# A change to a kernel

A Trainium2 kernel in raw Bass. Each change is traced through the code before it is run; then its result is given, and at the end why.

## The inputs

From the reference program:

~~~python
D_MODEL = 1024
BATCH = 1
SEQ = 256
DEPTH = 2
PLE_DIM = 256
ROPE_THETA = 500000.0
NORM_EPS = 1e-6
Q_BLOCK = 128
DA_HEADS = 4
DA_DQK = 64
DA_DV = 2 * DA_DQK
DA_ROT = DA_DQK // 4
SSD_HEADS = 8
SSD_HEADDIM = 64
SSD_DINNER = SSD_HEADS * SSD_HEADDIM
SSD_GROUPS = 2
SSD_DSTATE = 128
SSD_CONV = 4
SSD_CHUNK = 128
SSD_CONV_DIM = SSD_DINNER + 2 * SSD_GROUPS * SSD_DSTATE
GLA_HEADS = 4
GLA_DK = 64
GLA_DV = 128
GLA_GATE_RANK = 16
GLA_GATE_NORMALIZER = 16.0
GLA_CHUNK = 64
DA_WIDTH = DA_HEADS * DA_DV
GLA_WIDTH = GLA_HEADS * GLA_DV
MIX_WIDTH = DA_WIDTH + SSD_DINNER + GLA_WIDTH
D_FF = -(-8 * D_MODEL // (3 * 256)) * 256
IN_SIZES = (
    DA_HEADS * 2 * DA_DQK,
    DA_HEADS * 2 * DA_DQK,
    DA_WIDTH,
    SSD_DINNER,
    SSD_CONV_DIM,
    SSD_HEADS,
    GLA_HEADS * GLA_DK,
    GLA_HEADS * GLA_DK,
    GLA_WIDTH,
    GLA_WIDTH,
    GLA_GATE_RANK,
)
IN_COLS = sum(IN_SIZES)
IN_SPLITS = tuple(int(v) for v in np.cumsum(IN_SIZES)[:-1])
DEPTH_2 = 4
def setup_inputs(seed=0):
    out = dict(first_inputs(seed))
    for name, value in second_inputs(seed + 1).items():
        if name != "x":
            out[name + "_2"] = value
    return out
def setup_inputs(seed=0):
    import zlib
    import numpy as np
    out = dict(_drawn_inputs(seed))
    spreads = {}
    factors = {'da_q_norm': 5.793,
     'da_k_norm': 5.641,
     'da_lambda_q1': 4.074,
     'da_lambda_k2': 3.647,
     'da_sub_norm': 5.756,
     'ssd_conv_b': 2.928,
     'ssd_norm': 4.26,
     'gla_b_gate': 8.0,
     'gla_norm': 7.303,
     'ffn_norm': 3.312,
     'norm_gain_2': 7.431,
     'moba_qk_gain_2': 8.0,
     'swa_qk_gain_2': 8.0,
     'swa_sinks_2': 200.0}
    for name, (base, spread) in spreads.items():
        noise = np.random.default_rng([zlib.crc32(name.encode()), seed]).standard_normal(out[name].shape)
        drawn = base * np.exp(spread * noise) if base else spread * noise
        out[name] = __import__('jax').numpy.asarray(drawn.astype(out[name].dtype))
    for name, factor in factors.items():
        out[name] = (out[name] * factor).astype(out[name].dtype)
    return out
~~~

## The kernel

This version passes the check below. Parts that the changes do not touch are left out, as marked.

~~~python
import math
from contextlib import ExitStack
import numpy as np
import concourse.bass as bass
from concourse import mybir
F32 = mybir.dt.float32
F32R = mybir.dt.float32r
BF16 = mybir.dt.bfloat16
I32 = mybir.dt.int32
ALU = mybir.AluOpType
ACT = mybir.ActivationFunctionType
AX = mybir.AxisListType.X
P = 128
D = 1024
KT = D // P
S = 256
TT = S // P
FF = 2816
NF = FF // P
DEPTH = 2
DEPTH_2 = 4
# ... lines 22 to 27 left out
ADA_TILES = 6 * KT
TWO_PI_PARTS = (6.28125, 0.0019340515136718750, 1.2556659146e-06)
def constants():
# ... lines 31 to 33 left out
    ones = np.ones((P, P))
# ... lines 35 to 60 left out
    at, cols = {}, 0
    for name, a in parts.items():
        at[name] = (cols, cols + a.shape[1])
# ... lines 64 to 73 left out
SSD = dict.fromkeys("""ssd_conv ssd_u ssd_ln ssd_da ssd_act ssd_cum ssd_cumc ssd_xtok ssd_cb ssd_xe ssd_st
                       ssd_m ssd_stc ssd_y ssd_yg ssd_sq ssd_ss ssd_rs ssd_yn""".split(), 1) | dict(ssd_dif=2, ssd_dec=2)
GLA = dict.fromkeys("""gla_lr gla_pgk gla_u gla_ls gla_scan gla_ked gla_e gla_ev gla_dec gla_kee gla_tr gla_kt gla_att
                       gla_attm gla_states gla_st gla_o gla_sq gla_ss gla_rs gla_yn""".split(), 1)
# ... lines 78 to 84 stand in the diff
    if what == "down":
        return 3 * f + (4 if f < NF - 1 else 2) if isinstance(f, int) else 3 * f + 4
    if isinstance(f, int) and f == 0:
        return 0 if what == "gate" else 1
    return 3 * f - (1 if what == "gate" else 0)
def schedule():
    phases, at = [], {}
    def phase(kind, counts, **more):
        phases.append((kind, dict(at), more))
        for k, v in counts.items():
            at[k] = at.get(k, 0) + v
    def slots(base, uses):
        return {f"slot{base + n}": u for n, u in enumerate(uses)}
# ... lines 98 to 104 stand in the diff
            counts.update(w_high=2, **slots(SLOT_FF, [1, 1]))
        phase("norm", counts, split=split, **more)
    def attention(kind, n, **more):
# ... lines 108 to 122 stand in the diff
        attention("da", 4, layer=l)
        for g in range(2):
            phase("ssd", dict(SSD, **slots(SLOT_MIX, [1] * 8), **slots(SLOT_SMALL, [1])), layer=l, g=g)
        for g in range(2):
# ... lines 127 to 143 stand in the diff
def two_stacks(nc, a, table_dram, cols, out):
    phases = schedule()
    ctx = ExitStack()
    with ctx:
        ctx.enter_context(nc.allow_non_contiguous_dma(reason="small parameters"))
        def sb(name, shape, dt=F32):
            return ctx.enter_context(nc.sbuf_tensor(name, shape, dt))
        const = sb("const", [P, table_dram.shape[1]])
        xT = sb("xT", [P, KT, S])
        hT = sb("hT", [P, KT, S])
        sqT = sb("sqT", [P, KT, S])
        x_rows = sb("x_rows", [P, TT, D])
        p_rows = sb("p_rows", [P, TT, 256])
        wslot = sb("wslot", [P, SLOT_SMALL, D])
        wsmall = sb("wsmall", [P, 4, 256])
        pcol = sb("pcol", [P, 4, P])
        ada_bias = pcol[:, 2:4, :]
# ... lines 161 to 172 left out
        c_act = sb("c_act", [P, KT])
        mod = sb("mod", [P, DEPTH_2, ADA_TILES])
        mod_gain = sb("mod_gain", [P, DEPTH_2, 2, KT])
# ... lines 176 to 178 left out
        rs = sb("rs", [P, S])
        head_work = sb("head_work", [P, 5, 512])
        sq2, rs2, qkn, qkc, qk = (head_work[:, n, :] for n in range(5))
# ... lines 182 to 195 left out
        sink_now = sb("sink_now", [P, 2])
        y_sb = sb("y_sb", [P, 512])
# ... lines 198 to 203 stand in the diff
        cum = sb("cum", [P, 8])
        xe = sb("xe", [P, 4, 64])
# ... lines 206 to 215 left out
        h_hi = sb("h_hi", [P, KT, S], F32R)
        h_lo = sb("h_lo", [P, KT, S], F32R)
        w_hi = sb("w_hi", [P, PART_DOWN + 1, D], F32R)
# ... lines 219 to 225 stand in the diff
        bank = ctx.enter_context(nc.psum_tensor("bank", [P, 4, 512], F32))
        names = sorted({k for _, at, _ in phases for k in at if not k.startswith(("slot", "extra", "high", "unit_done"))})
        sem = {k: ctx.enter_context(nc.semaphore(k)) for k in names}
        slot_full = [ctx.enter_context(nc.semaphore(f"slot_full{n}")) for n in range(N_SLOTS)]
        slot_used = [ctx.enter_context(nc.semaphore(f"slot_used{n}")) for n in range(N_SLOTS)]
        slot_high = [ctx.enter_context(nc.semaphore(f"slot_high{n}")) for n in range(SLOT_FF)]
        unit_done = [ctx.enter_context(nc.semaphore(f"unit_done{n}")) for n in range(SLOT_FF)]
# ... lines 233 to 235 left out
        consts_ready = ctx.enter_context(nc.semaphore("consts_ready"))
# ... lines 237 to 246 left out
        def C(name, lo=0, hi=None):
            b, e = cols[name]
            return const[:, b + lo:(e if hi is None else b + hi)]
        def B(n, lo=0, hi=512):
            return bank[:, n, lo:hi]
# ... lines 252 to 274 left out
        loads = [
            (pos_i[:, :], a["positions"][0:1, :].broadcast_to([P, S])),
            (rows(0, 0, 16), a["attn_norm"].rearrange(tiles, p=P)),
            (rows(0, 16, 32), a["ffn_norm"].rearrange(tiles, p=P)),
            (rows(0, 32, 96), a["norm_gain_2"].rearrange("l n (t p) -> (l n t) p", p=P)),
            (rows(0, CONV_B, C_ROW), a["ssd_conv_b"].rearrange(tiles, p=P)),
# ... lines 281 to 302 left out
        block = ctx.enter_context(nc.Block())
        @block.sync
        def _(sp):
            def unit(w, row_tiles, col, width=P):
                return w[0:row_tiles * P, bass.ds(col, width)].rearrange("(k p) c -> p k c", p=P)
            def mix_slot(n):
                return wslot[:, n, :].rearrange("p (k c) -> p k c", k=KT)
            def load(n, dst, src, uses):
                sp.wait_ge(slot_used[n], uses)
                sp.dma_start(dst, src).then_inc(slot_full[n], 16)
# ... lines 313 to 316 left out
            for kind, at, ph in phases:
# ... lines 318 to 380 left out
                elif kind == "ffn":
                    wg, wu, wd = ffn_weights(ph)
                    ada = ph["ada"]
                    g_s, u_s, d_s = SLOT_FF, SLOT_FF + 1, SLOT_FF + 2
                    def ada_unit(n, col, need):
                        src = a["ada_w_2"][ada][2 * P * n:2 * P * n + 2 * P, bass.ds(col, ADA_BLOCK)]
                        load(SLOT_ADA + n, wslot[:, SLOT_ADA + n, :].rearrange("p (j c) -> p j c", j=2),
                             src.rearrange("(j p) c -> p j c", p=P), need)
# ... lines 389 to 398 left out
                    with sp.Fori(0, NF // 2 - 1) as i:
                        cols = [sp.snap((2 * i + b) * P + P) for b in range(2)]
                        rows = [sp.snap((2 * i + b) * P) for b in range(2)]
                        need = [sp.snap(2 * i + (base[n] + n % 2 + 1)) for n in range(6)]
# ... lines 403 to 411 left out
                    if ada is not None:
                        for n in range(ADA_SLOTS):
                            ada_unit(n, (ADA_BLOCKS - 1) * ADA_BLOCK, ADA_BLOCKS - 1 + u[SLOT_ADA + n] + 1)
                elif kind == "ple":
# ... lines 416 to 425 stand in the diff
            sp.dma_start(out[0].rearrange("(t p) d -> p t d", p=P), x_rows[:, :, :]).then_inc(stored, 16)
            sp.wait_ge(stored, 16)
        @block.tensor
        def _(pe):
            for n in range(N_SLOTS):
                pe.sem_inc(slot_used[n], 1)
            def wk(n, k):
                return wslot[:, n, P * k:P * k + P]
            def feature_tile(n, dst, uses, at=None):
                pe.wait_ge(slot_full[n], uses)
                for k in range(KT):
                    if at is not None:
                        pe.wait_ge(sem["h_ready"], at + k + 1)
                    mm = pe.matmul(dst, wk(n, k), hT[:, k, :], start=(k == 0), stop=(k == KT - 1))
                mm.then_inc(slot_used[n], 1)
                return mm
            def token_tiles(n, dst, uses):
                pe.wait_ge(slot_full[n], uses)
                for t in range(TT):
                    for k in range(KT):
                        mm = pe.matmul(dst(t), hT[:, k, P * t:P * t + P], wk(n, k), start=(k == 0), stop=(k == KT - 1))
                mm.then_inc(slot_used[n], 1)
            def three(dst, w, cols, hi, lo, start, stop):
# ... lines 449 to 454 stand in the diff
                pe.wait_ge(slot_used[n], ready)
                for k in range(KT):
                    if first is not None:
# ... lines 458 to 471 stand in the diff
                return mm
            def clear_acc():
# ... lines 474 to 476 left out
            def add_out(n, y, tiles=range(KT), free=True):
                for m in tiles:
                    mm = pe.matmul(acc[:, m, :], wk(n, m), y, start=False, stop=False, skip_group_check=True)
                if free:
                    mm.then_inc(slot_used[n], 1)
            pe.wait_ge(consts_ready, 1)
# ... lines 483 to 492 left out
            def attention(ph, at, first_h):
# ... lines 494 to 529 left out
                def values(i):
# ... lines 531 to 534 left out
                    pe.wait_ge(consts_ready, 1)
                    for hh in range(heads):
                        c = slice(width * hh, width * hh + width)
                        pe.matmul(bank[c, y_bank, 0:256], v_sb[:, 0, c], pt[:, hh, 0:256], start=True, stop=False)
                        mm = pe.matmul(bank[c, y_bank, 128:256], v_sb[:, 1, c], pt[:, hh, 256:384], start=False, stop=True)
# ... lines 540 to 549 stand in the diff
                def out_sums(i):
                    pe.wait_ge(sem["y_sq"], g("y_sq") + i + 1)
                    pe.matmul(B(2, 0, 256), C("ones"), ysq[:, 0:256], start=True, stop=True).then_inc(sem["y_ss"], 1)
                def out(i):
                    pe.wait_ge(slot_used[3], g("slot3") + i + 2)
                    pe.wait_ge(sem["y_ready"], g("y_ready") + i + 1)
                    split_out(PART_DOWN).then_inc(unit_done[3], 1)
# ... lines 557 to 596 left out
            for kind, at, ph in phases:
# ... lines 598 to 602 left out
                            pe.wait_ge(sem["squares"], g("squares") + k // 2 + 1)
                        mm = pe.matmul(B(0, 0, 256), C("ones"), sqT[:, k, :], start=(k == 0), stop=(k == KT - 1))
                    mm.then_inc(sem["sumsq"], 1)
# ... lines 606 to 662 left out
                elif kind == "gla":
# ... lines 664 to 692 left out
                    for c in range(3):
                        t, r = c // 2, slice(64 * (c % 2), 64 * (c % 2) + 64)
                        for hh in range(2):
                            d = slice(64 * hh, 64 * hh + 64)
                            dst = bank[d, 3, 0:P] if c == 1 else bank[d, 2, 256 + 64 * c:384 + 64 * c]
# ... lines 698 to 713 left out
                    pe.matmul(B(2), C("ones"), ysq[:, :], start=True, stop=True).then_inc(sem["gla_ss"], 1)
# ... lines 715 to 718 left out
                elif kind == "ffn":
                    ada = ph["ada"]
                    def up(f, b, first=False):
                        for n in range(2):
                            s = SLOT_FF + n
                            pe.wait_ge(slot_used[s], g(f"slot{s}") + f + 1)
                            for k in range(KT):
                                if first and n == 0:
                                    pe.wait_ge(sem["h_parts"], g("h_parts") - KT + k + 1)
# ... lines 728 to 730 left out
                    def down(f, b):
                        s = SLOT_FF + 2
                        pe.wait_ge(slot_used[s], g(f"slot{s}") + f + 2)
                        pe.wait_ge(sem["mid_ready"], g("mid_ready") + f + 1)
                        for m in range(KT):
# ... lines 736 to 752 stand in the diff
                    up(0, 0, first=True)
                    two_chunks(0, None)
                    with pe.Fori(1, NF // 2 - 1) as i:
# ... lines 756 to 767 stand in the diff
                    for kk in range(2):
                        for t in range(TT):
                            mm = pe.transpose(B(2, 256 * kk + P * t, 256 * kk + P * t + P), p_rows[:, t, P * kk:P * kk + P], ident)
                    mm.then_inc(sem["ple_t"], 1)
                    pe.wait_ge(sem["x_ready"], g("x_ready"))
                    pe.wait_ge(sem["ple_tc"], g("ple_tc") + 1)
# ... lines 774 to 780 stand in the diff
                                           stop=(k == KT - 1))
                        mm.then_inc(slot_used[s], 1)
                        s = SLOT_SMALL + 2 + b
                        pe.wait_ge(slot_full[s], 16 * (g(f"slot{s}") + i + 1))
                        for k in range(2):
# ... lines 786 to 793 stand in the diff
                elif kind == "store":
# ... lines 795 to 800 left out
        def _(act):
# ... lines 802 to 805 left out
            def copy(dst, src):
                return act.activation(dst, src, ACT.Copy)
# ... lines 808 to 828 left out
            act.activation(c_act[:, :], pcol[:, 0, C_ROW:SSD_G], ACT.Silu).then_inc(cact_ready, 1)
            act.wait_ge(x_turned, 1)
            load_p(0)
            def mix_high(n, part, loads):
# ... lines 833 to 839 stand in the diff
                mix_full = lambda n, i: unit_loads(at, att, n, i)
                heads = 1 if att == "da" else 2
                def whole(i, prior, more=True):
                    if i is not None:
                        act.wait_ge(unit_done[1], g("unit_done1") + i + 1)
                        if att == "sb":
                            copy(qk[:, :], B(0)).then_inc(sem["qk_ready"], 1)
                        else:
                            act.activation(sq2[:, :], B(0), ACT.Square).then_inc(sem["qk_sq"], 1)
                    if prior is not None:
                        for hh in range(heads):
# ... lines 851 to 853 left out
                            else:
                                act.wait_ge(sem["p_tr"], g("p_tr") + heads * prior + hh + 1)
                                copy(pt[:, hh, :], bank[:, 2 + hh, 0:384]).then_inc(sem["pt_ready"], 1)
# ... lines 857 to 859 left out
                    if prior is not None:
                        act.wait_ge(sem["pv_done"], g("pv_done") + prior + 1)
                        if att == "da":
                            act.activation(ysq[:, 0:256], B(1, 0, 256), ACT.Square).then_inc(sem["y_sq"], 1)
# ... lines 864 to 870 stand in the diff
                        inverse_root(rs[:, :], B(2, 0, 256), P).then_inc(sem["y_rs"], 1)
                    if i is not None and more:
                        for n in range(2):
                            mix_high(n, n, mix_full(n, i + 1))
                    if prior is not None and att == "da":
                        act.wait_ge(sem["y_whole"], g("y_whole") + prior + 1)
                        copy(y_hi[:, 0:256], y_sb[:, 0:256]).then_inc(sem["y_high"], 1)
                    if i is None:
                        return
                    for hh in range(2):
# ... lines 881 to 883 left out
                        else:
# ... lines 885 to 887 left out
                            if att == "swa":
                                act.activation(esink[:, 2 * hh:2 * hh + 2], nmx[:, 2 * hh:2 * hh + 2], ACT.Exp,
                                               bias=sink_now[:, hh:hh + 1])
# ... lines 891 to 898 stand in the diff
                whole(0, None)
# ... lines 900 to 903 left out
            def high(n, part, loads):
                act.wait_ge(slot_full[n], loads)
                copy(w_hi[:, part, :], wslot[:, n, :]).then_inc(sem["w_high"], 1)
            for kind, at, ph in phases:
                g = lambda k: at.get(k, 0)
# ... lines 909 to 915 stand in the diff
                            high(SLOT_FF + n, n, 16 * (g(f"slot{SLOT_FF + n}") + 1))
                    for q in range(4):
                        act.wait_ge(sem["x_ready"], g("x_ready") - 3 + q)
                        act.activation(sqT[:, 2 * q:2 * q + 2, :], xT[:, 2 * q:2 * q + 2, :], ACT.Square)\
                           .then_inc(sem["squares"], 1)
# ... lines 921 to 929 stand in the diff
                    act.wait_ge(sem["ssd_u"], g("ssd_u") + 1)
# ... lines 931 to 934 left out
                    act.activation(dts[:, 3, :], dts[:, 2, :], ACT.Ln, bias=1.0).then_inc(sem["ssd_ln"], 1)
                    act.wait_ge(sem["ssd_conv"], g("ssd_conv") + 1)
                    act.activation(xbc[:, :, :], conv[:, :, :], ACT.Silu)
                    act.wait_ge(slot_used[5], g("slot5") + 2)
# ... lines 939 to 991 left out
                elif kind == "ple":
                    act.wait_ge(sem["ple_t"], g("ple_t") + 1)
                    if ph["layer"] + 1 < DEPTH:
                        load_p(ph["layer"] + 1)
                    copy(qk[:, :], B(2)).then_inc(sem["ple_tc"], 1)
# ... lines 997 to 1003 stand in the diff
        @block.vector
        def _(dve):
            def stt(out, x, scalar, y, op0=ALU.mult, op1=ALU.mult):
                return dve.scalar_tensor_tensor(out=out, in0=x, scalar=scalar, in1=y, op0=op0, op1=op1)
            dve.memset(zero[:, :], 0.0)
            dve.memset(epst[:, :], EPS)
            dve.memset(attm[:, :, :], 0.0).then_inc(consts_ready, 1)
            dve.wait_ge(x_turned, 1)
            for q in range(4):
                dve.tensor_copy(xT[:, 2 * q:2 * q + 2, :], acc[:, 2 * q:2 * q + 2, :]).then_inc(sem["x_ready"], 1)
            dve.wait_ge(params_turned, 1)
            for n, r in enumerate((P, N_B, 96, 96)):
                last = dve.tensor_copy(pcol[:, n, 0:r], B(0, P * n, P * n + r))
# ... lines 1017 to 1056 left out
            def attention(ph, at):
# ... lines 1058 to 1100 left out
                def whole(i, prior, more=True):
# ... lines 1102 to 1115 left out
                    if att == "sb":
# ... lines 1117 to 1127 left out
                        for hh in range(2):
                            dve.wait_ge(sem["sb_log"], g("sb_log") + 2 * i + hh + 1)
                            dve.tensor_tensor(sm[:, hh, :], sm[:, hh, :], pr[:, hh, :], ALU.add)
# ... lines 1131 to 1138 stand in the diff
                    dve.tensor_tensor(two(qkc[:, :]), two(qkn[:, :]), per_tile(cos, 2), ALU.mult)
                    dve.wait_ge(sem["qk_rot"], g("qk_rot") + i + 1)
                    dve.tensor_tensor(two(qk[:, :]), two(B(0)), per_tile(sin, 2), ALU.mult)
                    dve.drain()
                    dve.tensor_tensor(qk[:, :], qk[:, :], qkc[:, :], ALU.add).then_inc(sem["qk_ready"], 1)
# ... lines 1144 to 1152 left out
                    for hh in range(2):
# ... lines 1154 to 1160 left out
                            dve.tensor_scalar(nmx[:, 2 * hh:2 * hh + 2], mx[:, 2 * hh:2 * hh + 2], sink_now[:, hh:hh + 1],
                                              -1.0, ALU.max, ALU.mult).then_inc(sem["negmax"], 1)
# ... lines 1163 to 1175 stand in the diff
            for kind, at, ph in phases:
                g = lambda k: at.get(k, 0)
                if kind == "norm":
# ... lines 1179 to 1207 stand in the diff
                    l, gr = ph["layer"], ph["g"]
                    tile_of = (2 * gr, 2 * gr + 1, 4 + gr, 6 + gr)
                    wcol = lambda w, j: pcol[:, 1, 32 * l + 8 * w + tile_of[j]:32 * l + 8 * w + tile_of[j] + 1]
                    for half in range(2):
                        dve.wait_ge(slot_used[1 + 2 * half], g(f"slot{1 + 2 * half}") + 2)
                        for w in range(3, -1, -1):
                            for j in (2 * half, 2 * half + 1):
                                src = B(half, 256 * (j % 2), 256 * (j % 2) + 256)
                                if w == 3:
                                    cb = CONV_B + 8 * l + tile_of[j]
                                    last = dve.tensor_scalar(conv[:, j, :], src, wcol(3, j), pcol[:, 0, cb:cb + 1], ALU.mult, ALU.add)
                                else:
                                    lag = 3 - w
                                    last = stt(conv[:, j, lag:S], src[:, 0:S - lag], wcol(w, j), conv[:, j, lag:S], ALU.mult, ALU.add)
# ... lines 1222 to 1288 left out
                elif kind == "gla":
# ... lines 1290 to 1313 left out
                    for r in (0, 64):
                        view = lambda ap: ap[r:r + 64].rearrange("p h (t s) -> p h t s", t=TT)[:, :, :, r:r + 64]
                        tri = C("tri64")[r:r + 64].unsqueeze(1).unsqueeze(1).broadcast_to([64, 2, TT, 64])
                        last = dve.tensor_tensor(view(attm[:, :, :]), view(bank[:, 0:2, 0:256]), tri, ALU.mult)
# ... lines 1318 to 1326 left out
                    two = lambda ap: ap.rearrange("p (a s) -> p a s", a=2)
# ... lines 1328 to 1330 left out
                elif kind == "add":
                    last, freed = ph["last"]
                    done = slot_used[int(last[4:])] if last[:4] == "slot" else \
                        unit_done[int(last[9:])] if last[:4] == "unit" else sem[last]
                    dve.wait_ge(done, g(last) + freed)
                    for q in range(4):
                        if ph["gate"] is None:
                            last = dve.tensor_tensor(xT[:, 2 * q:2 * q + 2, :], xT[:, 2 * q:2 * q + 2, :],
                                                     acc[:, 2 * q:2 * q + 2, :], ALU.add)
                        else:
                            l, part = ph["gate"]
                            for m in (2 * q, 2 * q + 1):
                                last = stt(xT[:, m, :], acc[:, m, :], mod[:, l, 8 * part + m:8 * part + m + 1], xT[:, m, :],
                                           ALU.mult, ALU.add)
# ... lines 1345 to 1370 stand in the diff
                            for n, what in enumerate(("gate", "up")):
                                low(SLOT_FF + n, 2 * (1 - b) + n, count + split_index(what, f + 1))
                        dve.wait_ge(sem["silu_ready"], g("silu_ready") + f + 1)
                        dve.tensor_tensor(mid[:, b, :], silu_g[:, b, :], B(b, 256, 512), ALU.mult).then_inc(sem["mid"], 1)
                        low(SLOT_FF + 2, PART_DOWN, count + split_index("down", f))
                        dve.wait_ge(sem["mid_high"], g("mid_high") + f + 1)
# ... lines 1377 to 1383 stand in the diff
                        for b in range(2):
# ... lines 1385 to 1398 stand in the diff
                            s = SLOT_SMALL + 2 + b
                            dve.wait_ge(slot_used[s], g(f"slot{s}") + i + 2)
                            dve.wait_ge(sem["ple_s"], 2 * i + (g("ple_s") + b + 1))
                            dve.tensor_tensor(sqT[:, bass.ds(2 * i + b, 1), :], silu_g[:, b:b + 1, :], bank[:, 2 * b + 1:2 * b + 2, 0:256],
                                              ALU.mult).then_inc(sem["ple_d"], 1)
                    dve.drain()
                    for q in range(4):
                        dve.tensor_tensor(xT[:, 2 * q:2 * q + 2, :], xT[:, 2 * q:2 * q + 2, :], sqT[:, 2 * q:2 * q + 2, :],
                                          ALU.add).then_inc(sem["x_ready"], 1)
                elif kind == "store":
                    dve.wait_ge(x_turned, 2)
                    for t in range(TT):
                        last = dve.tensor_copy(x_rows[:, t, :], acc[:, 4 * t:4 * t + 4, :].rearrange("p m s -> p (m s)"))
# ... lines 1412 to 1434 left out
~~~

## The check

Each version is built for the chip and then run in the instruction-level simulator with its race detector on. The run must end, and the outputs must be finite and agree with the reference within bounds. A version can fail by a data race, a semaphore race, a deadlock, NaN or inf, wrong values, a read of memory that it has not written, or a refusal by the build. The simulator fills memory that was never written with NaN and refuses most reads of bytes that still belong to an earlier tile.

## Change 1, to the kernel above

~~~diff
--- before.py
+++ after.py
@@ -78,7 +78,7 @@
 ADA_SLOTS = 4
 ADA_BLOCK = ADA_SLOTS * P
 ADA_BLOCKS = 6 * D // ADA_BLOCK
-SLOT_MIX, SLOT_ADA, SLOT_FF, SLOT_SMALL = 0, 4, 8, 11
+SLOT_MIX, SLOT_PLE, SLOT_ADA, SLOT_FF, SLOT_SMALL = 0, 2, 4, 8, 11
 N_SLOTS = 15
 PART_DOWN = 4
 def split_index(what, f):
@@ -98,7 +98,11 @@
     def split(uses):
         return {f"{k}{n}": u for n, u in enumerate(uses) for k in ("slot", "high", "unit_done")}
     def norm(split="", **more):
-        counts = dict(squares=4, sumsq=1, rstd=1, h_ready=KT)
+        counts = dict(squares=4, sumsq=1, rstd=1)
+        if split != "ffn" or more["stack"] == 1:
+            counts.update(h_ready=KT)
+        if more["gain"][0] == "two":
+            counts.update(h_scaled=KT)
         if split:
             counts.update(h_high=KT, h_parts=KT)
         if split == "ffn":
@@ -108,15 +112,19 @@
         counts = {k: v * n for k, v in KINDS[kind].items()}
         if kind == "swa":
             counts.update(extra1=n, extra2=n)
-        phase("att", dict(counts, **split([n] * 4)), att=kind, n=n, **more)
+        counts.update(split([n] * 4))
+        counts.update(high2=0, unit_done2=0)
+        phase("att", counts, att=kind, n=n, **more)
     def add(**more):
         phase("add", dict(x_ready=4), **more)
     def ffn(ada=None, **more):
         counts = dict(silu_ready=NF, mid=NF, mid_high=NF, mid_ready=NF, up_done=NF, down_done=NF,
                       w_high=3 * NF - 2, **slots(SLOT_FF, [NF - 1, NF - 1, NF]))
         if ada is not None:
-            counts.update(ada_sums=ADA_BLOCKS, **slots(SLOT_ADA, [ADA_BLOCKS] * ADA_SLOTS))
+            counts.update(ada_sums=ADA_BLOCKS, ada_stored=ADA_BLOCKS, **slots(SLOT_ADA, [ADA_BLOCKS] * ADA_SLOTS))
+        start = dict(at)
         phase("ffn", counts, ada=ada, **more)
+        return start
     phase("setup", dict(x_ready=4))
     for l in range(DEPTH):
         norm(gain=("attn", l), split="att", att="da")
@@ -127,17 +135,27 @@
             phase("gla", dict(GLA, **slots(SLOT_MIX, [1] * 8), **slots(SLOT_SMALL + 1, [1])), layer=l, g=g)
         add(gate=None, last=("slot7", 1))
         norm(gain=("ffn", l), split="ffn", layer=l, stack=1)
-        ffn(ada=l, layer=l, stack=1)
+        ada_at = ffn(ada=l, layer=l, stack=1)
         add(gate=None, last=("down_done", 0))
+        phase("ada_units", {}, ada=l, start=ada_at)
         phase("ple", dict(ple_t=1, ple_tc=1, ple_s=KT, ple_d=KT, x_ready=4,
-                          **slots(SLOT_SMALL + 2, [4] * 2), **slots(SLOT_MIX + 4, [4] * 2)), layer=l)
+                          **slots(SLOT_SMALL + 2, [4] * 2), **slots(SLOT_PLE, [4] * 2)), layer=l, start=ada_at)
+        phase("ada_end", {}, ada=l, start=ada_at)
+    ada_at = None
     for l in range(DEPTH_2):
         kind = ("sb", "moba", "swa")[l % 3]
         norm(gain=("two", l, 0), split="att", att=kind)
+        if ada_at:
+            phase("ada_units", {}, ada=l + 1, start=ada_at)
         attention(kind, 8, layer=l)
+        if ada_at:
+            phase("ada_end", {}, ada=l + 1, start=ada_at)
         add(gate=(l, 2), last=("unit_done3", 0))
         norm(gain=("two", l, 1), split="ffn", layer=l, stack=2)
-        ffn(ada=l + 2 if l + 2 < DEPTH_2 else None, layer=l, stack=2)
+        ada = l + 2 if l + 2 < DEPTH_2 else None
+        ada_at = ffn(ada=ada, layer=l, stack=2)
+        if ada is None:
+            ada_at = None
         add(gate=(l, 5), last=("down_done", 0))
     phase("store", dict())
     return phases
@@ -198,6 +216,7 @@
         y_hi = sb("y_hi", [P, 512], F32R)
         y_lo = sb("y_lo", [P, 512], F32R)
         ysq = sb("ysq", [P, 512])
+        ada_part, ada_rows = qkc, ysq
         conv, xbc = (x_rows[:, n, :].rearrange("p (j s) -> p j s", j=4) for n in range(2))
         z_sb = sb("z_sb", [P, 2, S])
         dts = sb("dts", [P, 8, 8])
@@ -219,7 +238,6 @@
         w_lo = sb("w_lo", [P, PART_DOWN + 1, D], F32R)
         attm = sb("attm", [P, 2, S])
         st_sb = pt[:, 0, :]
-        ada_part, ada_rows = qkc, qkn
         zero = sb("zero", [1, 512], BF16)
         epst = sb("epst", [P, 1])
         acc = ctx.enter_context(nc.psum_tensor("acc", [P, KT, S], F32))
@@ -416,10 +434,10 @@
                     l = ph["layer"]
                     with sp.Fori(0, KT // 2) as i:
                         col = [sp.snap((2 * i + b) * P) for b in range(2)]
-                        need = [sp.snap(i + u[SLOT_MIX + 4 + b] + 1) for b in range(2)]
+                        need = [sp.snap(i + u[SLOT_PLE + b] + 1) for b in range(2)]
                         sneed = [sp.snap(i + u[SLOT_SMALL + 2 + b] + 1) for b in range(2)]
                         for b in range(2):
-                            load(4 + b, mix_slot(4 + b), unit(a["ple_w_gate"][l], KT, col[b]), need[b])
+                            load(SLOT_PLE + b, mix_slot(SLOT_PLE + b), unit(a["ple_w_gate"][l], KT, col[b]), need[b])
                             load(SLOT_SMALL + 2 + b, wsmall[:, 2 + b, :].rearrange("p (k c) -> p k c", k=2),
                                  unit(a["ple_w_proj"][l], 2, col[b]), sneed[b])
             sp.wait_ge(rows_ready, 1)
@@ -449,6 +467,13 @@
                 pe.matmul(dst, w_hi[:, w, cols], hi, start=start, stop=False, skip_group_check=True)
                 pe.matmul(dst, w_hi[:, w, cols], lo, start=False, stop=False, skip_group_check=True)
                 return pe.matmul(dst, w_lo[:, w, cols], hi, start=False, stop=stop, skip_group_check=True)
+            def ada_sum(at, block):
+                s = SLOT_ADA + ADA_SLOTS - 1
+                pe.wait_ge(slot_used[s], at.get(f"slot{s}", 0) + block + 2)
+                pe.wait_ge(consts_ready, 1)
+                for m in range(ADA_SLOTS):
+                    mm = pe.matmul(B(3, m, m + 1), ada_rows[:, P * m:P * m + P], C("ones", 0, 1), start=True, stop=True)
+                mm.then_inc(sem["ada_sums"], 1)
             def k_cols(k):
                 return slice(P * k, P * k + P)
             def split_tile(n, part, dst, ready, first=None):
@@ -458,14 +483,6 @@
                         pe.wait_ge(sem["h_parts"], first + k + 1)
                     mm = three(dst, part, k_cols(k), h_hi[:, k, :], h_lo[:, k, :], k == 0, k == KT - 1)
                 mm.then_inc(unit_done[n], 1)
-            def split_tokens(part, dst, t):
-                tok = slice(P * t, P * t + P)
-                for k in range(KT):
-                    c = k_cols(k)
-                    pe.matmul(dst, h_hi[:, k, tok], w_hi[:, part, c], start=(k == 0), stop=False)
-                    pe.matmul(dst, h_hi[:, k, tok], w_lo[:, part, c], start=False, stop=False)
-                    mm = pe.matmul(dst, h_lo[:, k, tok], w_hi[:, part, c], start=False, stop=(k == KT - 1))
-                return mm
             def split_out(part, y=slice(0, S)):
                 for m in range(KT):
                     mm = three(acc[:, m, :], part, k_cols(m), y_hi[:, y], y_lo[:, y], False, False)
@@ -540,10 +557,15 @@
                     mm.then_inc(sem["pv_done"], 1)
                 def proj_v(i, t):
                     if t == 0:
-                        pe.wait_ge(slot_used[2], g("slot2") + i + 2)
-                    mm = split_tokens(2, B(1, 256 + P * t, 384 + P * t), t)
+                        loads = 32 if att == "swa" else 16
+                        pe.wait_ge(slot_full[2], 16 * (g("slot2") + g("extra2")) + loads * (i + 1))
+                        if isinstance(i, int):
+                            pe.wait_ge(sem["h_ready"], g("h_ready"))
+                    for k in range(KT):
+                        mm = pe.matmul(B(1, 256 + P * t, 384 + P * t), hT[:, k, P * t:P * t + P], wk(2, k),
+                                       start=(k == 0), stop=(k == KT - 1))
                     if t == 1:
-                        mm.then_inc(unit_done[2], 1)
+                        mm.then_inc(slot_used[2], 1)
                 def norm_sums(i):
                     pe.wait_ge(sem["qk_sq"], g("qk_sq") + i + 1)
                     pe.matmul(B(2), C("halves"), sq2[:, :], start=True, stop=True).then_inc(sem["qk_ss"], 1)
@@ -736,17 +758,10 @@
                             mm = three(acc[:, m, :], PART_DOWN, slice(P * m, P * m + P), mid_hi[:, b, :], mid_lo[:, b, :],
                                        False, False)
                         mm.then_inc(sem["down_done"], 1)
-                    def ada_sum(block):
-                        s = SLOT_ADA + ADA_SLOTS - 1
-                        pe.wait_ge(slot_used[s], g(f"slot{s}") + block + 2)
-                        pe.wait_ge(consts_ready, 1)
-                        for m in range(ADA_SLOTS):
-                            mm = pe.matmul(B(3, m, m + 1), ada_rows[:, P * m:P * m + P], C("ones", 0, 1), start=True, stop=True)
-                        mm.then_inc(sem["ada_sums"], 1)
                     def two_chunks(i, block):
                         up(2 * i + 1, 1)
                         if block is not None and ada is not None:
-                            ada_sum(block)
+                            ada_sum(at, block)
                         down(2 * i, 0)
                         up(2 * i + 2, 0)
                         down(2 * i + 1, 1)
@@ -756,12 +771,15 @@
                         two_chunks(i, i - 1)
                     up(NF - 1, 1)
                     if ada is not None:
-                        ada_sum(NF // 2 - 2)
+                        ada_sum(at, NF // 2 - 2)
                     down(NF - 2, 0)
                     down(NF - 1, 1)
                     if ada is not None:
-                        for block in range(NF // 2 - 1, ADA_BLOCKS):
-                            ada_sum(block)
+                        ada_sum(at, NF // 2 - 1)
+                elif kind == "ada_end":
+                    if at.get("ple_d"):
+                        pe.wait_ge(sem["ple_d"], at["ple_d"])
+                    ada_sum(ph["start"], ADA_BLOCKS - 1)
                 elif kind == "ple":
                     l = ph["layer"]
                     pe.wait_ge(p_loaded, 16 * (l + 1))
@@ -774,7 +792,7 @@
                     def ple_tile(i, b, reused):
                         if reused:
                             pe.wait_ge(sem["ple_d"], 2 * i + (g("ple_d") + b - 1))
-                        s = SLOT_MIX + 4 + b
+                        s = SLOT_PLE + b
                         pe.wait_ge(slot_full[s], 16 * (g(f"slot{s}") + i + 1))
                         for k in range(KT):
                             mm = pe.matmul(B(2 * b, 0, 256), wk(s, k), xT[:, k, :], start=(k == 0),
@@ -786,8 +804,9 @@
                             mm = pe.matmul(B(2 * b + 1, 0, 256), wsmall[:, 2 + b, P * k:P * k + P],
                                            qk[:, 256 * k:256 * k + 256], start=(k == 0), stop=(k == 1))
                         mm.then_inc(slot_used[s], 1)
-                    for b in range(2):
-                        ple_tile(0, b, False)
+                    ple_tile(0, 0, False)
+                    pe.wait_ge(sem["ada_stored"], ph["start"].get("ada_stored", 0) + ADA_BLOCKS - 1)
+                    ple_tile(0, 1, False)
                     with pe.Fori(1, KT // 2) as i:
                         for b in range(2):
                             ple_tile(i, b, True)
@@ -833,7 +852,7 @@
                 act.wait_ge(slot_full[n], loads)
                 copy(w_hi[:, part, :], wslot[:, n, :]).then_inc(slot_high[n], 1)
             def unit_loads(at, att, n, i):
-                return 16 * (at.get(f"slot{n}", 0) + at.get(f"extra{n}", 0)) + (32 if att == "swa" and n in (1, 2) else 16) * (i + 1)
+                return 16 * (at.get(f"slot{n}", 0) + at.get(f"extra{n}", 0)) + (32 if att == "swa" and n == 1 else 16) * (i + 1)
             def attention(ph, at):
                 att = ph["att"]
                 g = lambda k: at.get(k, 0)
@@ -864,7 +883,7 @@
                         else:
                             copy(y_hi[:, 0:256], B(3, 0, 256)).then_inc(sem["y_high"], 1)
                     if i is not None:
-                        act.wait_ge(unit_done[2], g("unit_done2") + i + 1)
+                        act.wait_ge(slot_used[2], g("slot2") + i + 2)
                         copy(v_sb[:, :, 0:P], B(1, 256, 512).rearrange("p (t d) -> p t d", t=TT)).then_inc(sem["v_copied"], 1)
                     if prior is not None and att == "da":
                         act.wait_ge(sem["y_ss"], g("y_ss") + prior + 1)
@@ -891,8 +910,6 @@
                             act.activation(pr[:, hh, 128:384], sm[:, hh, 128:384], ACT.Exp,
                                            bias=nmx[:, 2 * hh + 1:2 * hh + 2],
                                            accum_out=sums[:, 2 * hh + 1:2 * hh + 2]).then_inc(sem["exps"], 1)
-                    if more:
-                        mix_high(2, 2, mix_full(2, i + 1))
                     if prior is not None:
                         act.wait_ge(unit_done[3], g("unit_done3") + i)
                     mix_high(3, PART_DOWN, mix_full(3, i))
@@ -909,7 +926,7 @@
                 if kind == "norm":
                     act.preload_act_table_set(LN_EXP)
                     if ph["split"] == "att":
-                        for n in range(3):
+                        for n in range(2):
                             mix_high(n, n, unit_loads(at, ph["att"], n, 0))
                     if ph["split"] == "ffn":
                         for n in range(2):
@@ -921,9 +938,16 @@
                     act.wait_ge(sem["sumsq"], g("sumsq") + 1)
                     inverse_root(rs[:, :], B(0, 0, 256), D).then_inc(sem["rstd"], 1)
                     if ph["split"]:
+                        gain = ph["gain"]
                         for k in range(KT):
-                            act.wait_ge(sem["h_ready"], g("h_ready") + k + 1)
-                            copy(h_hi[:, k, :], hT[:, k, :]).then_inc(sem["h_high"], 1)
+                            if gain[0] == "two":
+                                act.wait_ge(sem["h_scaled"], g("h_scaled") + k + 1)
+                                c = 24 * gain[2] + k
+                                ins = act.activation(h_hi[:, k, :], sqT[:, k, :], ACT.Identity, bias=mod[:, gain[1], c:c + 1])
+                            else:
+                                act.wait_ge(sem["h_ready"], g("h_ready") + k + 1)
+                                ins = copy(h_hi[:, k, :], hT[:, k, :])
+                            ins.then_inc(sem["h_high"], 1)
                 elif kind == "att":
                     attention(ph, at)
                 elif kind == "ssd":
@@ -997,7 +1021,7 @@
                     act.preload_act_table(ACT.Sigmoid)
                     with act.Fori(0, KT // 2) as i:
                         for b in range(2):
-                            s = SLOT_MIX + 4 + b
+                            s = SLOT_PLE + b
                             act.wait_ge(slot_used[s], g(f"slot{s}") + i + 2)
                             act.activation(silu_g[:, b, :], B(2 * b, 0, 256), ACT.Sigmoid)\
                                .then_inc(sem["ple_s"], 1)
@@ -1131,8 +1155,6 @@
                             dve.drain()
                             dve.tensor_tensor(lb[:, hh, :], lb[:, hh, :], sm[:, hh, :], ALU.subtract)
                             dve.tensor_tensor(sm[:, hh, :], sm[:, hh, :], C("past"), ALU.mult).then_inc(sem["sb_spm"], 1)
-                        if more:
-                            mix_low(2, 2, i + 1)
                         return
                     dve.drain()
                     two = lambda ap: ap.rearrange("p (a s) -> p a s", a=2)
@@ -1163,13 +1185,32 @@
                         else:
                             dve.tensor_scalar(nmx[:, 2 * hh:2 * hh + 2], mx[:, 2 * hh:2 * hh + 2], -1.0, None,
                                               ALU.mult).then_inc(sem["negmax"], 1)
-                    if more:
-                        mix_low(2, 2, i + 1)
                 whole(0, None)
                 with dve.Fori(0, ph["n"] - 2) as j:
                     whole(j + 1, j)
                 whole(ph["n"] - 1, ph["n"] - 2, more=False)
                 whole(None, ph["n"] - 1)
+            def ada_unit(at, ada, i, n, waits):
+                s = SLOT_ADA + n
+                for j in range(2):
+                    k = 2 * n + j
+                    dve.drain()
+                    if j == 0:
+                        dve.wait_ge(slot_full[s], 16 * (at.get(f"slot{s}", 0) + i + 1))
+                    w, c = wslot[:, s, ADA_BLOCK * j:ADA_BLOCK * j + ADA_BLOCK], c_act[:, k:k + 1]
+                    if k == 0:
+                        last = dve.tensor_scalar(ada_part[:, :], w, c, None, ALU.mult)
+                    else:
+                        if k == KT - 1 and waits:
+                            ada_store(at, ada, i - 1)
+                        last = stt((ada_rows if k == KT - 1 else ada_part)[:, :], w, c, ada_part[:, :], ALU.mult, ALU.add)
+                last.then_inc(slot_used[s], 1)
+            def ada_store(at, ada, block):
+                dve.wait_ge(sem["ada_sums"], at.get("ada_sums", 0) + block + 1)
+                c = ADA_SLOTS * block
+                dve.tensor_tensor(mod[:, ada, bass.ds(c, ADA_SLOTS)], B(3, 0, ADA_SLOTS),
+                                  ada_bias[:, ada // 2, bass.ds(48 * (ada % 2) + c, ADA_SLOTS)], ALU.add)\
+                   .then_inc(sem["ada_stored"], 1)
             def low(n, part, count):
                 dve.wait_ge(sem["w_high"], count)
                 dve.tensor_tensor(w_lo[:, part, :], wslot[:, n, :], w_hi[:, part, :], ALU.subtract).then_inc(slot_used[n], 1)
@@ -1179,29 +1220,30 @@
                     gain = ph["gain"]
                     w = gain_of(gain)
                     if ph["split"] == "att":
-                        for n in range(3):
+                        for n in range(2):
                             low_of(n, n, g(f"high{n}") + 1)
                     if ph["split"] == "ffn":
                         for n in range(2):
                             low(SLOT_FF + n, n, g("w_high") + n + 1)
                     dve.wait_ge(sem["rstd"], g("rstd") + 1)
                     shifted = gain[0] == "two"
+                    shift = lambda k: mod[:, gain[1], 24 * gain[2] + k:24 * gain[2] + k + 1]
                     def h_low(k):
                         dve.wait_ge(sem["h_high"], g("h_high") + k + 1)
-                        dve.tensor_tensor(h_lo[:, k, :], hT[:, k, :], h_hi[:, k, :], ALU.subtract).then_inc(sem["h_parts"], 1)
-                    if shifted:
+                        if shifted:
+                            ins = stt(h_lo[:, k, :], sqT[:, k, :], shift(k), h_hi[:, k, :], ALU.add, ALU.subtract)
+                        else:
+                            ins = dve.tensor_tensor(h_lo[:, k, :], hT[:, k, :], h_hi[:, k, :], ALU.subtract)
+                        ins.then_inc(sem["h_parts"], 1)
+                    for k in range(KT + 2):
+                        if k < KT:
+                            stt((sqT if shifted else hT)[:, k, :], xT[:, k, :], w[:, k:k + 1], rs[:, :])\
+                                .then_inc(sem["h_scaled" if shifted else "h_ready"], 1)
+                        if k >= 2:
+                            h_low(k - 2)
+                    if shifted and ph["split"] == "att":
                         for k in range(KT):
-                            stt(sqT[:, k, :], xT[:, k, :], w[:, k:k + 1], rs[:, :])
-                        dve.drain()
-                    for k in range(KT + 2):
-                        if k < KT and shifted:
-                            c = 24 * gain[2] + k
-                            dve.tensor_scalar(hT[:, k, :], sqT[:, k, :], mod[:, gain[1], c:c + 1], None, ALU.add)\
-                               .then_inc(sem["h_ready"], 1)
-                        elif k < KT:
-                            stt(hT[:, k, :], xT[:, k, :], w[:, k:k + 1], rs[:, :]).then_inc(sem["h_ready"], 1)
-                        if k >= 2 and ph["split"]:
-                            h_low(k - 2)
+                            dve.tensor_scalar(hT[:, k, :], sqT[:, k, :], shift(k), None, ALU.add).then_inc(sem["h_ready"], 1)
                 elif kind == "att":
                     attention(ph, at)
                 elif kind == "ssd":
@@ -1345,26 +1387,6 @@
                         last.then_inc(sem["x_ready"], 1)
                 elif kind == "ffn":
                     ada = ph["ada"]
-                    def ada_unit(i, n, waits):
-                        s = SLOT_ADA + n
-                        for j in range(2):
-                            k = 2 * n + j
-                            dve.drain()
-                            if j == 0:
-                                dve.wait_ge(slot_full[s], 16 * (g(f"slot{s}") + i + 1))
-                            w, c = wslot[:, s, ADA_BLOCK * j:ADA_BLOCK * j + ADA_BLOCK], c_act[:, k:k + 1]
-                            if k == 0:
-                                last = dve.tensor_scalar(ada_part[:, :], w, c, None, ALU.mult)
-                            else:
-                                if k == KT - 1 and waits:
-                                    ada_store(i - 1)
-                                last = stt((ada_rows if k == KT - 1 else ada_part)[:, :], w, c, ada_part[:, :], ALU.mult, ALU.add)
-                        last.then_inc(slot_used[s], 1)
-                    def ada_store(block):
-                        dve.wait_ge(sem["ada_sums"], g("ada_sums") + block + 1)
-                        c = ADA_SLOTS * block
-                        dve.tensor_tensor(mod[:, ada, bass.ds(c, ADA_SLOTS)], B(3, 0, ADA_SLOTS),
-                                          ada_bias[:, ada // 2, bass.ds(48 * (ada % 2) + c, ADA_SLOTS)], ALU.add)
                     def step(f, b, i, more=True, waits=True):
                         count = g("w_high") - 1
                         if more:
@@ -1377,7 +1399,7 @@
                         dve.tensor_tensor(mid_lo[:, b, :], mid[:, b, :], mid_hi[:, b, :], ALU.subtract).then_inc(sem["mid_ready"], 1)
                         if ada is not None:
                             for n in range(2 * b, 2 * b + 2):
-                                ada_unit(i, n, waits)
+                                ada_unit(at, ada, i, n, waits)
                     for b in range(2):
                         step(b, b, 0, waits=False)
                     with dve.Fori(1, NF // 2 - 1) as i:
@@ -1385,14 +1407,18 @@
                             step(2 * i + b, b, i)
                     step(NF - 2, 0, NF // 2 - 1)
                     step(NF - 1, 1, NF // 2 - 1, more=False)
-                    if ada is not None:
-                        for n in range(ADA_SLOTS):
-                            ada_unit(ADA_BLOCKS - 1, n, True)
-                        ada_store(ADA_BLOCKS - 1)
-                        dve.drain()
-                        for n in range(2):
-                            c = 32 + 8 * (2 * ada + n)
-                            stt(mod_gain[:, ada, n, :], mod[:, ada, 8 + 24 * n:16 + 24 * n], 1.0, pcol[:, 0, c:c + 8], ALU.add, ALU.mult)
+                elif kind == "ada_units":
+                    ada_store(ph["start"], ph["ada"], ADA_BLOCKS - 2)
+                    for n in range(ADA_SLOTS):
+                        ada_unit(ph["start"], ph["ada"], ADA_BLOCKS - 1, n, False)
+                elif kind == "ada_end":
+                    ada = ph["ada"]
+                    ada_store(ph["start"], ada, ADA_BLOCKS - 1)
+                    dve.drain()
+                    for n in range(2):
+                        c = 32 + 8 * (2 * ada + n)
+                        stt(mod_gain[:, ada, n, :], mod[:, ada, 8 + 24 * n:16 + 24 * n], 1.0, pcol[:, 0, c:c + 8], ALU.add, ALU.mult)
+                    dve.drain()
                 elif kind == "ple":
                     with dve.Fori(0, KT // 2) as i:
                         for b in range(2):
~~~

### Trace

1. The hunks, in order.
 - Constants: `SLOT_PLE = 2`.
 - `norm`: counts `h_ready` and `h_scaled` conditionally.
 - `attention`: `high2=0, unit_done2=0`.
 - `ffn`: counts `ada_stored` and returns `start`. New phases `ada_units` and `ada_end` surround `ple` in stack 1 and the attention in stack 2.
 - Aliases: `ada_rows` moves from `qkn` to `ysq`.
 - SP, PE, ACT: PLE weights move from slots 4,5 to 2,3.
 - PE: `ada_sum` hoisted, `split_tokens` removed, `proj_v` reads `hT` and `wk(2,k)` and increments `slot_used[2]`. PLE gains an `ada_stored` wait; `ada_end` is added.
 - ACT: unit 2 is no longer split; V copy waits `slot_used[2]`; `h_hi` of "two" norms comes from `sqT` plus bias.
 - DVE: `mix_low(2)` removed, `ada_unit`/`ada_store` hoisted, norm reordered, two phase kinds added.

2. Ada block counts. `ADA_BLOCKS` = 6144/512 = 12 and NF = 22. DVE steps f=0..21 give i=0..10, so 11 blocks are computed inside `ffn`; `ada_units` does block 11. PE: the loop i=1..9 sums blocks 0..8, then `ada_sum(at, NF // 2 - 2)` is 9, then 10, and `ada_end` sums 11. DVE stores 0..9 inside steps i=1..10, 10 in `ada_units`, 11 in `ada_end`. That is twelve of each, matching `ada_sums` and `ada_stored`.

3. Does each wait have its increment? `ada_sum` for block 11 needs `slot_used[7]` at start+13: one initial increment plus twelve units. `ada_store(10)` needs `ada_sums` at start+11, met by the end of PE's `ffn`. The block 11 load is issued in SP's `ffn` phase with need start+12, met after eleven units. No cycle appears.

4. Which layer do the stack 2 phases serve? At l=1, `ada_at` comes from l=0 with ada=2, and `ada=l + 1` is 2. At l=2 it is 3. At l=3 `ada_at` is None. `mod[2]` is finished during layer 1, before `norm(gain=("two", 2, 0))`. Good.

5. Bank 3 in PLE. `ple_tile(0, 1, ...)` writes `B(3,0,256)`, where block 10's sums lie. The added wait for `ada_stored` at start+11 puts the DVE read first (11 for the first layer, 23 for the second). Tile (0,0) uses banks 0 and 1 only. Afterwards `pe.wait_ge(sem["ple_d"], at["ple_d"])`, with the ple counts included (8, then 16), orders DVE's bank 3 reads before the block 11 sum.

6. Bank 3 in stack 2 attention. Could PE write it before `ada_store(10)` reads it? DVE runs `norm`, then `ada_units`, so PE may begin projections. The printed early destinations are B(1) for V and B(2) for norm sums, with B(0) read for q and k. The overlapped kinds are moba and swa, whose `qk_ready` comes from DVE's rotary code after `ada_units`; scores cannot precede it. At the end, the last `out` waits `y_ready`, and the probability copies precede `pt_ready`, so the block 11 sum follows bank 3's readers. Next bank 3 users wait on `h_parts`, produced by DVE after `ada_end`.

7. `ysq` as `ada_rows`. The printed attention writer is under `if att == "da"`, and no overlapped attention is "da". PLE does not use it. In layer 1, ACT's square into `ysq` waits `pv_done`, after PE's `ada_end`. The GLA read of `ysq` precedes the add that precedes `ffn`. Each rewrite by DVE follows `ada_store`'s wait; `ada_units` stores block 10 first, which makes `waits=False` safe. `qkc` as partial sum is consumed before DVE's rotary write.

8. DVE read after write in `norm`. The Trainium skill's VectorE page warns that the pipeline drain does not make a same-engine read safe. The old `dve.drain()` is gone. `stt` into `sqT[k]` increments `h_scaled`; ACT waits it, writes `h_hi[k]`, increments `h_high`; `h_low(k)` waits `h_high` at k+1 before reading `sqT[k]`. For k=0 the read comes after k=2's issue and that wait; for k=7 it is the last trip. The later `hT` loop runs after all eight waits. The semaphore chain replaces the drain.

9. Values: `h_lo` = (`sqT` + shift) − `h_hi`, with ACT computing the same `sqT` + bias. ACT reads `mod` after `h_scaled`, issued behind the DVE writes and closing `drain` of `ada_end`. Bias is a [P,1] column, legal for ACTIVATE. V uses fp32 operands, the form `feature_tile` already uses, so precision does not fall.

10. `hT` hazards. PE waits `h_ready` at g, which includes this norm's eight, on the integer trips. Stack 2 ffn norms neither increment nor count it, and their consumer waits `h_parts`. The next `hT` rewrite follows an add waiting on PE's last output, later in PE order than every `proj_v`; the skill's TensorE page says matmuls complete in program order.

11. Slot 2 counting. Each unit adds one to `slot_used[2]`, now from PE at t=1; ACT waits g+i+2, initial one included. `norm` and both DVE branches stop incrementing it, so there is one increment per unit. Swa: `proj_v` takes 16·(slot2+extra2)+32·(i+1), what `unit_loads` gave. Layer 3 (sb) carries extra2. PLE's `slot_full` formula lacks extras, but swa is later. SP, PE and ACT agree on slots 2 and 3, and the schedule counts four uses each.

12. Did the removed `mix_low(2)` wait order anything else, such as `sm` or `nmx` rewrites against ACT's exponentials? ACT still runs `mix_high(3, ...)` after them, and the next unit's `Square` or `qk_ready` also follows them; DVE's next score work depends on that chain. DVE's slot 3 line is left out, but the `Square` chain suffices. V's bank reuse wait is in omitted lines.

13. Forecast: all counts balance and no fault was met. The riskiest new access is PLE's write of bank 3 against DVE's read of block 10, closed by the `ada_stored` wait; next is the drain-free `sqT` read, closed by `h_high`. Residual doubt lies in omitted uses of `ysq`, `qkc` and bank 3. A pass is expected.

Verdict before the run: it passes the check (chance of passing: 84 in 100).

### Result

The version passed the check.

## Why change 1 passed

A near version failed with a data race:

~~~text
PsumBankConflict: PSUM bank conflict (core 0): PE WRITE(bank) and the earlier DVE READ(bank) both use PSUM bank 7, partitions 0-31, and nothing orders them: the earlier instruction is DVE instruction #520 and engine PE is only synchronized with DVE instructions through #512.
Prior Instruction I-9741 : DVE TensorTensor wait:S[ada_sums]>=11 out=[dt.float32@mod_set+40:[[192, 128], [1, 4]]] in=[dt.float32@bank_set+1536:[[2048, 128], [1, 4]], dt.float32@pcol_set+296:[[512, 128], [1, 4]]] op=AluOpType.add 
[cut]
~~~

From that version to this one:

~~~diff
--- before.py
+++ after.py
@@ -122,5 +122,5 @@
                       w_high=3 * NF - 2, **slots(SLOT_FF, [NF - 1, NF - 1, NF]))
         if ada is not None:
-            counts.update(ada_sums=ADA_BLOCKS, **slots(SLOT_ADA, [ADA_BLOCKS] * ADA_SLOTS))
+            counts.update(ada_sums=ADA_BLOCKS, ada_stored=ADA_BLOCKS, **slots(SLOT_ADA, [ADA_BLOCKS] * ADA_SLOTS))
         start = dict(at)
         phase("ffn", counts, ada=ada, **more)
@@ -140,5 +140,5 @@
         phase("ada_units", {}, ada=l, start=ada_at)
         phase("ple", dict(ple_t=1, ple_tc=1, ple_s=KT, ple_d=KT, x_ready=4,
-                          **slots(SLOT_SMALL + 2, [4] * 2), **slots(SLOT_PLE, [4] * 2)), layer=l)
+                          **slots(SLOT_SMALL + 2, [4] * 2), **slots(SLOT_PLE, [4] * 2)), layer=l, start=ada_at)
         phase("ada_end", {}, ada=l, start=ada_at)
     ada_at = None
@@ -805,6 +805,7 @@
                                            qk[:, 256 * k:256 * k + 256], start=(k == 0), stop=(k == 1))
                         mm.then_inc(slot_used[s], 1)
-                    for b in range(2):
-                        ple_tile(0, b, False)
+                    ple_tile(0, 0, False)
+                    pe.wait_ge(sem["ada_stored"], ph["start"].get("ada_stored", 0) + ADA_BLOCKS - 1)
+                    ple_tile(0, 1, False)
                     with pe.Fori(1, KT // 2) as i:
                         for b in range(2):
@@ -1209,5 +1210,6 @@
                 c = ADA_SLOTS * block
                 dve.tensor_tensor(mod[:, ada, bass.ds(c, ADA_SLOTS)], B(3, 0, ADA_SLOTS),
-                                  ada_bias[:, ada // 2, bass.ds(48 * (ada % 2) + c, ADA_SLOTS)], ALU.add)
+                                  ada_bias[:, ada // 2, bass.ds(48 * (ada % 2) + c, ADA_SLOTS)], ALU.add)\
+                   .then_inc(sem["ada_stored"], 1)
             def low(n, part, count):
                 dve.wait_ge(sem["w_high"], count)
@@ -1407,6 +1409,7 @@
                     step(NF - 1, 1, NF // 2 - 1, more=False)
                 elif kind == "ada_units":
+                    ada_store(ph["start"], ph["ada"], ADA_BLOCKS - 2)
                     for n in range(ADA_SLOTS):
-                        ada_unit(ph["start"], ph["ada"], ADA_BLOCKS - 1, n, True)
+                        ada_unit(ph["start"], ph["ada"], ADA_BLOCKS - 1, n, False)
                 elif kind == "ada_end":
                     ada = ph["ada"]
~~~

The tightest place is PSUM bank 3 of `bank` when `ple` runs between `ada_units` and `ada_end`. Block 10's sums sit in `B(3, 0, ADA_SLOTS)` until DVE reads them in `ada_store(..., ADA_BLOCKS - 2)`, while PE's `ple_tile(0, 1, ...)` writes `B(2 * b + 1, 0, 256)`, which is `B(3, 0, 256)` for b=1. PE is held by `pe.wait_ge(sem["ada_stored"], ph["start"].get("ada_stored", 0) + ADA_BLOCKS - 1)`, start+11, reached when block 10's store, the eleventh, completes with `.then_inc(sem["ada_stored"], 1)`.

The near version had neither the increment nor the wait. Its message names a DVE TensorTensor with `S[ada_sums]>=11`, reading `bank_set+1536` (3·512, bank 3 of `bank`) and writing `mod_set+40` (4·10): block 10's store. PE's conflicting instruction is not printed; likely it is the projection matmul of `ple_tile(0, 1, ...)`, since the added wait stands just before it. There the store also came late, inside `ada_unit` at k=7; now it opens `ada_units`, which moves the read earlier but alone orders nothing for PE.

The rule comes from the message; the PSUM page agrees that engines must be kept apart by bank and quadrant, and states that such a collision raises an error on trn2.

The trace in hindsight. The forecast was right, and step 5 decided it: it found the bank 3 write, the block 10 read and the wait at start+11 (11, then 23), the pair the near version's message supports. The counts recheck: twelve units, sums and stores; `slot_used[7]` at start+13 for block 11; `ple_d` at 8, then 16. Steps 6, 7, 11 and 12 rest partly on left-out lines: attention's score destinations and y path, other uses of `ysq` and `qkc`, the setup and slot 3 code. The pass settles those doubts for the simulator's run only; nothing here was run on a chip.

To carry over. When a PSUM result's last read is moved past later phases, list each PE write to that bank in those phases and check that a wait that covers the read, such as one on the reader's own completion increment or on that of a later compute instruction of its engine (as `qk_ready` in step 6), precedes the first.
